# A change to a kernel

A Trainium2 kernel in Tile. Each change is traced through the code before it is run; then its result is given, and at the end why.

## The inputs

From the reference program:

~~~python
D_MODEL = 2048
BATCH = 1
SEQ = 256
DEPTH = 2
HEAD_DIM = 128
MIX_WIDTH = D_MODEL
GDN_HEADS = MIX_WIDTH // (2 * HEAD_DIM)
GDN_WIDTH = GDN_HEADS * HEAD_DIM
LRU_WIDTH = MIX_WIDTH - GDN_WIDTH
LRU_BLOCK = HEAD_DIM
LRU_BLOCKS = LRU_WIDTH // LRU_BLOCK
FOX_HEADS = MIX_WIDTH // (2 * HEAD_DIM)
FOX_WIDTH = FOX_HEADS * HEAD_DIM
MOBA_HEADS = (MIX_WIDTH - FOX_WIDTH) // HEAD_DIM
MOBA_WIDTH = MOBA_HEADS * HEAD_DIM
CONV_WIDTH = 4
GDN_CHUNK = 64
LRU_C = 8.0
FOX_Q_BLOCK = 128
MOBA_BLOCK = 256
MOBA_TOPK = 3
MOBA_Q_CHUNK = 16
ROPE_THETA = 500000.0
ROPE_DIM = HEAD_DIM // 4
D_FF = ((8 * D_MODEL + 3 * 256 - 1) // (3 * 256)) * 256
NORM_EPS = 1e-6
N_EVEN = (DEPTH + 1) // 2
N_ODD = DEPTH // 2
AB_SIZES = (GDN_WIDTH, GDN_WIDTH, GDN_WIDTH, GDN_WIDTH, GDN_HEADS, GDN_HEADS, LRU_WIDTH, LRU_WIDTH)
AB_IN = 4 * GDN_WIDTH + 2 * GDN_HEADS + 2 * LRU_WIDTH
CD_SIZES = (FOX_WIDTH, FOX_WIDTH, FOX_WIDTH, FOX_HEADS, MOBA_WIDTH, MOBA_WIDTH, MOBA_WIDTH)
~~~

The reference program's inputs, by name, type and shape:

~~~text
x: float32 [1, 256, 2048]
ab_norm: float32 [1, 2048]
ab_w_in: float32 [1, 2048, 6160]
ab_conv_qkv: float32 [1, 4, 3072]
ab_a_log: float32 [1, 8]
ab_dt_bias: float32 [1, 8]
ab_out_norm: float32 [1, 128]
ab_lru_conv_w: float32 [1, 4, 1024]
ab_lru_conv_b: float32 [1, 1024]
ab_lru_wa: float32 [1, 8, 128, 128]
ab_lru_ba: float32 [1, 1024]
ab_lru_wx: float32 [1, 8, 128, 128]
ab_lru_bx: float32 [1, 1024]
ab_lru_lambda: float32 [1, 1024]
ab_w_out: float32 [1, 2048, 2048]
cd_norm: float32 [1, 2048]
cd_w_in: float32 [1, 2048, 6152]
cd_f_bias: float32 [1, 8]
cd_w_out: float32 [1, 2048, 2048]
ffn_norm: float32 [2, 2048]
ffn_w_gate: float32 [2, 2048, 5632]
ffn_w_up: float32 [2, 2048, 5632]
ffn_w_down: float32 [2, 5632, 2048]
final_norm: float32 [2048]
~~~

## The kernel

This version passes the check below. Parts that the changes do not touch are left out, as marked.

~~~python
import concourse.bass as bass
from concourse import mybir
from concourse.mybir import dt
F32, F32R, I32 = dt.float32, dt.float32r, dt.int32
AF = mybir.ActivationFunctionType
ALU = mybir.AluOpType
AX = mybir.AxisListType
PSUM = bass.MemoryType.PSUM
D = 2048
T = 256
NK = D // 128
NH = 8
FF = 5632
NJ = FF // 128
NB = FF // 512
# ... lines 16 to 34 left out
    def tile(self, *a, **k):
        return self.pool.tile(*a, **k)
def body(tc, A, out):
    nc = tc.nc
    PE, S, V, G = nc.tensor, nc.scalar, nc.vector, nc.gpsimd
# ... lines 40 to 43 left out
    res = pool("res", 1)
    wr = pool("wr", 3)
    wh = pool("wh", 4)
    wl = pool("wl", 3)
    acc = pool("acc", 4, space=PSUM)
    msp = pool("msp", 4, space=PSUM)
    mx, ogp, fp = Phase(), Phase(), Phase()
    loads, more, extra, paused, few = [0], [], [0], [0], [5]
# ... lines 52 to 54 left out
        ogp.pool = sub("og" if mixer else "hid", 3 if mixer else 1)
        fp.pool = ogp.pool if mixer else sub("fp", 1)
        mx.pool = sub("mx" if mixer else "fx", 1)
# ... lines 58 to 60 left out
    def ms(shape, name):
        return msp.tile(shape, F32, tag="ms", name=name)
    h = res.tile([128, 2, D], F32, name="h")
    X = res.tile([128, NK, 2, T], F32R, name="X", tag="X")
# ... lines 65 to 73 left out
    tb = {n: tab[:, a:b] for n, (a, b) in TAB.items()}
    cl = {n: col[:, a:b] for n, (a, b) in COL.items()}
    def rsqrt(y, x, tmp):
        V.tensor_scalar(out=tmp.bitcast(I32), in0=x.bitcast(I32), scalar1=1, scalar2=None, op0=ALU.logical_shift_right)
        V.tensor_scalar(out=y.bitcast(I32), in0=tmp.bitcast(I32), scalar1=-1, scalar2=0x5F3759DF,
                        op0=ALU.mult, op1=ALU.add)
# ... lines 80 to 87 left out
        V.scalar_tensor_tensor(out=u, in0=x, scalar=-1.0, in1=x, op0=ALU.mult, op1=ALU.min)
# ... lines 89 to 92 left out
        V.tensor_tensor(out=z, in0=z, in1=u, op=ALU.mult)
        V.tensor_tensor(out=z2, in0=z, in1=z, op=ALU.mult)
        V.tensor_scalar(out=y, in0=z2, scalar1=2.0 / 19, scalar2=2.0 / 17, op0=ALU.mult, op1=ALU.add)
        V.tensor_tensor(out=y, in0=y, in1=z2, op=ALU.mult)
# ... lines 97 to 114 left out
        while what not in done:
# ... lines 116 to 119 left out
    def tick():
        count[0] += 1
        if paused[0]:
            return
        n = 0
        odd = not more and count[0] % 2
        for t in list(tasks)[::turns[0]]:
            if count[0] - t[0] >= t[2] and n < (2 if more else 4) and not (odd and t[2] > 1):
                step(t)
                n += 1
    def load(src):
        loads[0] += 1
        if more and loads[0] > 0 and loads[0] % 7 in (1, 3, 5, 6):
            raw = mx.tile([128, 1024], F32, name="raw4", tag="raw4", bufs=4)
        elif extra[0] and loads[0] > -8 and loads[0] % 5 in (2, 4):
            raw = mx.tile([128, 1024], F32, name="raw4", tag="raw4", bufs=2)
        else:
            raw = wr.tile([128, 1024], F32, name="raw")
        nc.sync.dma_start(raw, src)
        return raw
    def split(raw):
        hi = wh.tile([128, 1024], F32R, name="whi")
        lo = wl.tile([128, 1024], F32R, name="wlo")
# ... lines 143 to 145 left out
    def unit(src):
        return split(load(src))
    def wstat(src, wide=False, mid=None, spare=False):
        n = 2 if wide else 1
        P = ms([128, n, T], "Pw") if spare else acc.tile([128, n, T], F32, name="Pw", tag="acc")
        for u in range(2):
            hi, lo = (t.rearrange("p (k n) -> p k n", n=128) for t in unit(src[u]))
# ... lines 153 to 165 left out
    def first(src, n, w):
        m = T + n * 128
        xw = [h.rearrange("p a b -> p (a b)")] + [ogp.tile([128, 4 * D // 2], F32, name=f"xw{i}", tag="og") for i in range(3)]
        xw = [t[:, 0:4 * m].rearrange("p (k n) -> p k n", n=m) for t in xw]
        Ps = [acc.tile([128, T], F32, name="Pw", tag="acc") for _ in range(n)]
        for a, b in [(k, k + 1) for k in range(6)] + [(k, k + 2) for k in range(6, NK, 2)]:
            nc.sync.dma_start(xw[a // 4][:, a % 4:a % 4 + b - a], src[:, a:b])
            if b == 12:
                nc.sync.dma_start(tab[:, 0:NTAB0], A["tab"][:, 0:NTAB0])
                nc.sync.dma_start(col[:, 16:], A["col"][:, 16:])
        for u in range(NK // 2):
            hi = wh.tile([128, 1024], F32R, name="whi")
            lo = wl.tile([128, 1024], F32R, name="wlo")
            for a, b in [(0, 1), (1, 2)] if u < 3 else [(0, 2)]:
                ks = range(2 * u + a, 2 * u + b)
                for k in ks:
                    x = xw[k // 4][:, k % 4, 0:T]
                    S.activation(X[:, k, 0], x, AF.Copy, scale=w[:, k:k + 1])
                    V.scalar_tensor_tensor(out=X[:, k, 1], in0=x, scalar=w[:, k:k + 1], in1=X[:, k, 0].bitcast(F32),
                                           op0=ALU.mult, op1=ALU.subtract)
                raw = xw[u // 2][:, u % 2 * 2 + a:u % 2 * 2 + b, T:]
                c = slice(512 * a, 512 * b)
                rows = lambda t: t[:, c].rearrange("p (k n) -> p k n", n=n * 128)
                if u == a == 0:
                    V.tensor_copy(rows(hi), raw)
                else:
                    S.copy(rows(hi), raw)
                V.tensor_sub(rows(lo), raw, rows(hi).bitcast(F32))
                for k in ks:
                    for i, P in enumerate(Ps):
                        ws = slice((k % 2 * n + i) * 128, (k % 2 * n + i + 1) * 128)
                        PE.matmul(P, hi[:, ws], X[:, k, 0], start=k == 0, stop=False)
                        PE.matmul(P, hi[:, ws], X[:, k, 1], start=False, stop=False)
                        PE.matmul(P, lo[:, ws], X[:, k, 0], start=False, stop=k == NK - 1)
            if u % 2:
                sq = xw[u // 2][:, :, 0:T]
                tc.keep_in_program_order(S.activation(sq, sq, AF.Square))
        return Ps, [t[:, :, 0:T] for t in xw]
    def squares(sq):
        add = lambda a, b: V.tensor_tensor(out=a, in0=a, in1=b, op=ALU.add)
# ... lines 206 to 213 left out
        P = ms([128, 2], "Prs")
        for t in range(2):
            PE.matmul(P[:, t:t + 1], c[:, 0, t * 128:(t + 1) * 128], tb["ones"][:, 0:1], start=True, stop=True)
        rstd(P)
    def scaled(P, name, scale=1.0, tag="t1", bufs=5):
        a = mx.tile([128, T], F32, name=name, tag=tag, bufs=bufs)
        S.copy(a, P[:, 1])
        V.tensor_tensor(out=a, in0=P[:, 0], in1=a, op=ALU.add)
        if scale == 1.0:
            V.tensor_tensor(out=a, in0=a, in1=nrm["rb"], op=ALU.mult)
        else:
            V.scalar_tensor_tensor(out=a, in0=a, scalar=scale, in1=nrm["rb"], op0=ALU.mult, op1=ALU.mult)
        return a
    def xstat(xk, srcs, tail=0):
        Ps = [acc.tile([128, 512], F32, name=f"Px{t}", tag="acc") for t in range(2)]
        n = len(srcs) * 2
        held = []
        for u, src in enumerate(srcs):
            w = [t.rearrange("p (k n) -> p k n", n=512) for t in unit(src)]
            held.append((u, w))
            if u < len(srcs) - tail:
                todo, held = [(u, w, (0, 1))], []
            elif u < len(srcs) - 1:
                continue
            else:
                todo = [(*x, (t,)) for t in range(2) for x in held]
            for u1, (hi, lo), tt in todo:
                for kk in range(2):
                    k = 2 * u1 + kk
                    x = xk(k)
                    for t in tt:
                        ts = slice(t * 128, (t + 1) * 128)
                        PE.matmul(Ps[t], x[:, 0, ts], hi[:, kk], start=k == 0, stop=False)
                        PE.matmul(Ps[t], x[:, 0, ts], lo[:, kk], start=False, stop=False)
                        PE.matmul(Ps[t], x[:, 1, ts], hi[:, kk], start=False, stop=k == n - 1)
            tick()
        return Ps
    ssp = res.tile([128, 2, 4], F32, name="ssp")
# ... lines 252 to 258 stand in the diff
        if late:
            yield
        for kt in range(4 * g, 4 * g + 4):
            P = ms([128, T], "Pt")
            for t in range(2):
                PE.transpose(P[:, t * 128:(t + 1) * 128], h[:, t, kt * 128:(kt + 1) * 128], tb["ident"])
            S.activation(X[:, kt, 0], P, AF.Copy, scale=w[:, kt:kt + 1])
            V.scalar_tensor_tensor(out=X[:, kt, 1], in0=P, scalar=w[:, kt:kt + 1], in1=X[:, kt, 0].bitcast(F32),
                                   op0=ALU.mult, op1=ALU.subtract)
    def rstd(P=None):
        x = mx.tile([128, 2], F32, name="rx", tag="sm", bufs=12)
        tmp = mx.tile([128, 2], F32, name="rt", tag="sm", bufs=12)
        rs = res.tile([128, 2], F32, name="rs", tag="rs", bufs=2)
        if P is None:
            V.tensor_reduce(out=x, in_=ssp, axis=AX.X, op=ALU.add)
            P = x
        V.tensor_scalar(out=x, in0=P, scalar1=1.0 / D, scalar2=EPS, op0=ALU.mult, op1=ALU.add)
        rsqrt(rs, x, tmp)
        nrm["rs"] = rs
    def rstd_rows():
        rs = nrm["rs"]
        dg = mx.tile([128, 2, 128], F32, name="dg", tag="t1", bufs=few[0])
        P = ms([128, 2, 128], "Prb")
        for t in range(2):
            V.tensor_scalar_mul(dg[:, t], tb["ident"], rs[:, t:t + 1])
            PE.matmul(P[:, t], tb["ones"], dg[:, t], start=True, stop=True)
        rb = res.tile([128, T], F32, name="rb", tag="rb", bufs=1)
        S.copy(rb, P.rearrange("p a b -> p (a b)"))
        nrm["rb"] = rb
    def out_proj(xk, srcs4, then=None, tail=0):
        for g in range(4):
            Ps = xstat(xk, srcs4(g), tail if g == 3 else 0)
            for t in range(2):
                hs = h[:, t, g * 512:(g + 1) * 512]
                V.tensor_tensor(out=hs, in0=Ps[t], in1=hs, op=ALU.add)
            if then:
                then(g)
    def norm_then(w):
        def f(g):
            sumsq(g)
            start(to_x(g, w, late=True))
            if g == 3:
                finish()
        return f
    def halves(t):
        hi = fp.tile([128, 1024], F32R, name="thi", tag="thi", bufs=2)
        lo = fp.tile([128, 1024], F32R, name="tlo", tag="tlo", bufs=2)
        S.copy(hi, t)
        V.tensor_sub(lo, t, hi.bitcast(F32))
        return hi, lo
    def total(a, b, t=None):
        if t is None:
            t = mx.tile([128, 1024], F32, name="T", tag="T", bufs=2)
# ... lines 312 to 318 stand in the diff
        for i, x, y, op in ((0, a21, a22, ALU.subtract), (1, a11, a21, ALU.subtract), (2, c[:, 0], a11, ALU.subtract), (3, a12, c[:, 2], ALU.add)):
            V.tensor_tensor(out=c[:, i], in0=x, in1=y, op=op)
            if 0 < i < 3:
                yield
        S.copy(r[:, 0], c)
        yield
# ... lines 325 to 331 stand in the diff
        def __init__(self, t, n):
            self.t, self.n, self.i = t, n, 0
        def add(self, A, B):
            hi, lo = (t.rearrange("p (k n) -> p k n", n=512) for t in B)
            for kk in range(2):
                xh, xl = A(kk)
                PE.matmul(self.t, xh, hi[:, kk], start=self.i == kk == 0, stop=False)
                PE.matmul(self.t, xh, lo[:, kk], start=False, stop=False)
                PE.matmul(self.t, xl, hi[:, kk], start=False, stop=kk == 1 and self.i == self.n - 1)
            self.i += 1
    def sums():
        return mx.tile([128, 4, 512], F32, name="e", tag="e", bufs=1)
    def ends(M):
        e = sums()
        S.copy(e[:, 0], M[0].t)
        V.tensor_tensor(out=e[:, 1], in0=M[2].t, in1=e[:, 0], op=ALU.add)
        V.tensor_tensor(out=e[:, 2], in0=M[3].t, in1=e[:, 1], op=ALU.add)
        V.tensor_tensor(out=e[:, 1::2], in0=M[1].t.rearrange("p (a n) -> p a n", a=1).to_broadcast([128, 2, 512]),
# ... lines 350 to 415 stand in the diff
            def g(w):
                held.append((i, f, w))
                if len(held) == len(last):
                    for t in range(2):
                        for i1, f1, w1 in sorted(held, key=lambda z: z[0]):
                            f1(w1, (t,))
# ... lines 422 to 464 stand in the diff
        plain = [(i, u) for m in range(nd) if m not in comb for u in (2 * m, 2 * m + 1) for i in range(2)]
        if pairs:
            plain = [plain[j] for k in range(0, len(plain), 4) for j in (k, k + 2, k + 1, k + 3)]
        n, ns = len(plain) // 2, len(comb)
        F = [[Bank(acc.tile([128, 512], F32, name=f"F{t}{i}", tag="acc"), n + (ns if t * i == 0 else 0)) for i in range(2)]
             for t in range(2)]
        M = [Bank(ms([128, 512], f"M{j}"), ns) for j in range(4)] if ns else []
        def xs(k, t):
            return [x(k)[:, j, t * 128:(t + 1) * 128] for j in range(2)]
        def seven(m):
            c = comb[m]()
            cx = lambda i: lambda kk: [c[:, j, i, kk] for j in range(2)]
            q = lambda j, t: lambda kk: xs(4 * m + 2 * j + kk, t)
            b11 = load(src(0, 2 * m))
            M[0].add(q(0, 0), split(b11))
            yield
            b12 = load(src(1, 2 * m))
            t, w = total(b11, b12)
            if more:
                G.dma_start(b12, src(1, 2 * m + 1), accum_op=ALU.add)
            M[1].add(cx(0), w)
            yield
            b22 = load(src(1, 2 * m + 1))
            F[0][1].add(cx(3), split(b22))
            yield
            if not more:
                M[3].add(cx(1), total(b12, b22, b12)[1])
                yield
            t, w = total(t, b22, t)
            M[2].add(cx(2), w)
            yield
            b21 = load(src(0, 2 * m + 1))
            F[0][0].add(q(1, 0), split(b21))
            yield
            F[1][0].add(q(1, 1), total(t, b21, t)[1])
            yield
            if more:
                M[3].add(cx(1), halves(b12))
                yield
        sevens = [s for m in comb for s in [seven(m)] for _ in range(7)]
        trail = trail or (3 if ns == 1 and nd > 3 else 2)
        gaps = max(len(plain) - lead - trail, 1)
        held, e, k = [], None, 0
        for j, (i, u) in enumerate(plain):
            if j in hooks:
                hooks[j]()
            w = unit(src(i, u))
            held.append((i, u, w))
            if j < len(plain) - tail:
                todo, held = [(*held[0], (0, 1))], []
            elif j < len(plain) - 1:
                continue
            else:
                todo = [(*y, (t,)) for t in range(2) for y in sorted(held, key=lambda y: y[0])]
            for i1, u1, w1, tt in todo:
                for t in tt:
                    F[t][i1].add(lambda kk: xs(2 * u1 + kk, t), w1)
            tick()
            while k < len(sevens) and k < (j - lead + 2) * len(sevens) // gaps:
                next(sevens[k])
                k += 1
                if k == len(sevens):
                    e = ends(M)
                paused[0] = not more and k < len(sevens)
# ... lines 529 to 550 stand in the diff
                for P, d in o["P"]:
                    V.tensor_tensor(out=d[:, :, 1], in0=P, in1=d[:, :, 0].bitcast(F32), op=ALU.subtract)
                if want:
                    o["c"] = combine(o["f"])
                    next(o["c"])
            def part():
# ... lines 557 to 663 stand in the diff
        yield
        w = mx.tile([128, NK, 2, n], F32R, name="sw2", tag="t2", bufs=4)
        S.copy(w[:, :, 0], raw)
        V.tensor_sub(w[:, :, 1], raw, w[:, :, 0].bitcast(F32))
        yield
        P = ms([2 * n, 2 * T], "Ps")
        for k in range(NK):
            PE.matmul(P, w[:, k].rearrange("p a b -> p (a b)"), X[:, k].rearrange("p a b -> p (a b)"),
                      start=k == 0, stop=k == NK - 1)
        sp = mx.tile([2 * n, 2, T], F32, name="sp", tag="t2", bufs=4)
        S.copy(sp.rearrange("p a b -> p (a b)"), P)
        yield
        Q = ms([128, 2, n], "Psq")
        e = tb[f"e{n}"][0:2 * n]
        for t in range(2):
            for i in range(2):
                PE.matmul(Q[:, t], sp[:, i, t * 128:(t + 1) * 128], e, start=i == 0, stop=i == 1)
        o = mx.tile([128, 2, n], F32, name="so", tag="so", bufs=1)
        for t in range(2):
            V.tensor_scalar_mul(o[:, t], Q[:, t], nrm["rs"][:, t:t + 1])
        return o
    def conv(P, w, bias=None):
        x = mx.tile([128, T], F32, name="cx", tag="cx", bufs=2)
        if len(P.shape) == 3:
            S.copy(x, P[:, 1])
            V.tensor_tensor(out=x, in0=P[:, 0], in1=x, op=ALU.add)
            P = x
        V.tensor_tensor(out=x, in0=P, in1=nrm["rb"], op=ALU.mult)
        c = mx.tile([128, T], F32, name="cv", tag="cv", bufs=4)
        if bias is None:
            S.activation(c, x, AF.Copy, scale=w[:, 3:4])
        else:
            S.activation(c, x, AF.Identity, scale=w[:, 3:4], bias=bias)
        for i in range(1, 4):
            V.scalar_tensor_tensor(out=c[:, i:], in0=x[:, 0:T - i], scalar=w[:, 3 - i:4 - i], in1=c[:, i:],
                                   op0=ALU.mult, op1=ALU.add)
        return c
    def mixer0():
        W = A["w0w"]
# ... lines 703 to 706 left out
        def gates():
            ba = yield from small_proj(A["w0s"], 16)
# ... lines 709 to 721 left out
            Pc = ms([128, 2, 16], "Pcum")
            PE.matmul(Pc[:, 0], tb["u"], ggf, start=True, stop=True)
            PE.matmul(Pc[:, 1], tb["vm"], ggf, start=True, stop=True)
# ... lines 725 to 736 left out
        HS = mx.tile([128, 8, T], F32, name="HS", tag="hs", bufs=1)
        def lru_tile(n, P, lw):
# ... lines 739 to 741 left out
            Pg = ms([128, 2, T], "Pgate")
# ... lines 743 to 789 left out
        def pair_task(pr):
            hds = (2 * pr, 2 * pr + 1)
            gr, h0 = divmod(hds[0], 4)
# ... lines 793 to 819 left out
            c2, hs = cols[gr][:, :, :, h0:h0 + 2], slice(hds[0], hds[0] + 2)
# ... lines 821 to 886 left out
                V.tensor_scalar_mul(Xi[:, :, 16 * i:16 * i + 16], Xs, tb["half"][:, i:i + 1])
# ... lines 888 to 1001 left out
                V.scalar_tensor_tensor(out=d[:, :, 1], in0=PT, scalar=cl["on"][:, 0:1], in1=d[:, :, 0].bitcast(F32),
                                       op0=ALU.mult, op1=ALU.subtract)
# ... lines 1004 to 1012 left out
        waiting, qks, vals = [], {}, {}
        def convs(n):
            for hd, which, P in [waiting.pop(0) for _ in waiting[:n]]:
# ... lines 1016 to 1022 left out
        def ready():
            rstd_rows()
            start(gates())
        order = [(2 * p + i, which) for p in range(4) for i, which in ((0, 0), (0, 1), (1, 0), (1, 1), (0, 2), (1, 2))]
        tile_of = lambda hd, which: W[16 + 3 * hd + which]
        Ps, sq = first(A["xw"], 4, cl["n0"])
        waiting += [(*o, P) for o, P in zip(order, Ps)]
        start(squares(sq), 1)
        for n, o in enumerate(order[4:]):
            waiting.append((*o, wstat(tile_of(*o), True, mid=ready if n == 1 else None, spare=n < 3)))
# ... lines 1033 to 1043 left out
        lsc.append(ogp.tile([128, 2, 8, T], F32, name="lsc", tag="og"))
# ... lines 1045 to 1064 left out
    def mixer1():
# ... lines 1066 to 1098 left out
        cx = [None, None]
        def combs(m):
            cx[m] = combine_x(X[:, 4 * m:4 * m + 4], cmb[:, m])
        def values(i):
            hooks = ({5: lambda: combs(0), 8: rstd, 11: lambda: start(forget(), 1)}, {})[i]
            F, e = block(lambda c, u: A["w1x"][2 * i + c, u], lambda k: X[:, k],
                         {m: lambda m=m: cx[m] for m in range(1 + i)}, 4, hooks, lead=(7, 2)[i], trail=2, pairs=i == 0)
            rs = nrm["rs"]
            for t in range(2):
                for c in range(2):
                    y = e[:, 2 * t + c]
                    S.activation(y, y, AF.Copy, scale=rs[:, t:t + 1])
                    V.scalar_tensor_tensor(out=vv[:, i, t, c * 512:(c + 1) * 512], in0=F[t][c], scalar=rs[:, t:t + 1], in1=y,
                                           op0=ALU.mult, op1=ALU.add)
        def attend(i, hd, q, k, O):
# ... lines 1114 to 1126 left out
            blocks = (p[:, 0], p[:, 1:3].rearrange("p a b -> p (a b)"))
# ... lines 1128 to 1190 left out
    def first_half(g, twice=False):
        if g is None:
            fo.append(res.tile([128, 3, D], F32, name="fin", tag="X"))
# ... lines 1194 to 1205 left out
    def second_half(add):
# ... lines 1207 to 1217 left out
        def ready(t, g, eng=nc.sync):
            if g < 2:
                S.activation(o[:, t, cs[g]], o[:, t, cs[g]], AF.Copy, scale=y[t])
            else:
                V.scalar_tensor_tensor(out=o[:, t, cs[g]], in0=h[:, t, cs[g]], scalar=y[t], in1=o[:, 2, cs[g]],
                                       op0=ALU.mult, op1=ALU.mult)
            eng.dma_start(out[:, t, cs[g]], o[:, t, cs[g]])
# ... lines 1225 to 1246 left out
    part, pre, xf, yf, zf = (res.tile([128, 2], F32, name=f"fin{i}") for i in range(5))
# ... lines 1248 to 1250 left out
def layout(inputs):
    import numpy as np
    I = {k: np.asarray(v) for k, v in inputs.items()}
# ... lines 1254 to 1270 left out
    first = [w0[:, c:c + 128].reshape(NK, 128, 128).transpose(1, 0, 2) for c in (cols[16], cols[17], cols[19], cols[20])]
# ... lines 1272 to 1301 left out
    half = 16
# ... lines 1303 to 1314 left out
def kernel(**inputs):
# ... lines 1316 to 1321 left out
    A = {n: nc.dram_tensor(f"in_{n}", a.shape, dt.from_np(a.dtype), kind="ExternalInput").ap() for n, a in arrays.items()}
# ... lines 1323 to 1327 left out
~~~

## The check

Each version is built for the chip and then run in the instruction-level simulator with its race detector on. The run must end, and the outputs must be finite and agree with the reference within bounds. A version can fail by a data race, a semaphore race, a deadlock, NaN or inf, wrong values, a read of memory that it has not written, or a refusal by the build. The simulator fills memory that was never written with NaN and refuses most reads of bytes that still belong to an earlier tile. Tile gives a tile its slot at its first write; tiles of one tag take their slots in the order in which the code first writes them, while other ready work may be reordered; a deadlock over slots is found when the kernel is built.

## Change 1, to the kernel above

~~~diff
--- before.py
+++ after.py
@@ -252,7 +252,7 @@
     nrm = {}
     def sumsq(g, *ts):
         for t in ts or range(2):
-            j = (mx.tile([128, 1024], F32, name="junk", tag="T", bufs=2)[:, 0:512] if more else
+            j = (mx.tile([128, 1024], F32, name="junk", tag="a", bufs=1)[:, 0:512] if more else
                  mx.tile([128, 512], F32, name="junk", tag="t2", bufs=4))
             S.activation(j, h[:, t, g * 512:(g + 1) * 512], AF.Square, accum_out=ssp[:, t, g:g + 1])
     def to_x(g, w, late=False):
@@ -312,7 +312,7 @@
         V.tensor_tensor(out=t, in0=a, in1=b, op=ALU.add)
         return t, halves(t)
     def combine(f, r=None):
-        c = mx.tile([128, 4, 2, 128], F32, name="cc4", tag="T", bufs=2)
+        c = mx.tile([128, 4, 2, 128], F32, name="cc4", **(dict(tag="a", bufs=1) if more else dict(tag="T", bufs=2)))
         if r is None:
             r = fp.tile([128, 2, 4, 2, 128], F32R, name="comb", tag="comb", bufs=4)
         a11, a21, a12, a22 = (f[t][:, 2 * j:2 * j + 2] for j in range(2) for t in range(2))
@@ -325,7 +325,7 @@
         V.tensor_tensor(out=r[:, 1], in0=c, in1=r[:, 0].bitcast(F32), op=ALU.subtract)
         return r
     def combine_x(x4, r=None):
-        f = mx.tile([128, 4, T], F32, name="cf", tag="T", bufs=2)
+        f = mx.tile([128, 4, T], F32, name="cf", **(dict(tag="de", bufs=1) if more else dict(tag="T", bufs=2)))
         V.tensor_tensor(out=f, in0=x4[:, :, 0].bitcast(F32), in1=x4[:, :, 1].bitcast(F32), op=ALU.add)
         return run(combine([f[:, :, t * 128:(t + 1) * 128] for t in range(2)], r))
     class Bank:
@@ -350,66 +350,104 @@
                         in1=e[:, 1:3], op=ALU.subtract)
         return e
     class Step:
-        def __init__(self, high, use, unit=None):
-            self.high, self.use, self.unit = high, use, unit
-    def steps(src, x, comb, nd, early, late):
-        ns = len(comb)
-        plain = [(i, u) for m in range(nd) if m not in comb for u in (2 * m, 2 * m + 1) for i in range(2)]
-        n, F, M = len(plain) // 2, {}, {}
-        def bank(t, i):
-            if (t, i) not in F:
-                F[t, i] = Bank(acc.tile([128, 512], F32, name=f"F{t}{i}", tag="acc"), n + (ns if t * i == 0 else 0))
-            return F[t, i]
-        def bank7(j):
-            if j not in M:
-                M[j] = Bank(ms([128, 512], f"M{j}"), ns)
-            return M[j]
-        def xs(k, t):
-            return [x(k)[:, j, t * 128:(t + 1) * 128] for j in range(2)]
-        def high(i, u, b, name):
-            def f():
-                b[name] = load(src(i, u))
-                return b[name]
-            return f
-        def simple(i, u):
+        def __init__(self, fetch, use, ready=None, after=None, unit=None):
+            self.fetch, self.use, self.ready, self.after, self.unit = fetch, use, ready, after, unit
+            self.needs = []
+    class Mix:
+        def __init__(self, src, x, comb, nd, pool, tag, first=False):
+            self.pool, self.tag, self.comb, self.ns = pool, tag, comb, len(comb)
+            self.n = 2 * (nd - self.ns)
+            self.F, self.left = {}, {}
+            self.src, self.x = src, x
+            sevens = [self.seven(m) for m in comb]
+            self.early = [y[i] for i in range(4) for y in sevens]
+            self.direct = [y[i] for i in range(4, 7) for y in sevens]
+            self.plain = [self.simple(i, u, first) for m in range(nd) if m not in comb for u in (2 * m, 2 * m + 1) for i in range(2)]
+            self.after = []
+        def bank(self, t, i):
+            if (t, i) not in self.F:
+                self.F[t, i] = self.pool.tile([128, 512], F32, name=f"F{t}{i}", tag=self.tag)
+                self.left[t, i] = [0, self.ns, self.ns + self.n + self.ns * (t * i == 0)]
+            return self.F[t, i]
+        def add(self, t, i, A, w):
+            P = self.bank(t, i)
+            z = self.left[t, i]
+            hi, lo = (v.rearrange("p (k n) -> p k n", n=512) for v in w)
+            z[0] += 1
+            skip = 0 < z[1] < z[0]
+            for kk in range(2):
+                xh, xl = A(kk)
+                PE.matmul(P, xh, hi[:, kk], start=z[0] == 1 and kk == 0, stop=False, skip_group_check=skip)
+                PE.matmul(P, xh, lo[:, kk], start=False, stop=False, skip_group_check=skip)
+                PE.matmul(P, xl, hi[:, kk], start=False, stop=kk == 1 and z[0] in z[1:], skip_group_check=skip)
+        def xs(self, k, t):
+            return [self.x(k)[:, j, t * 128:(t + 1) * 128] for j in range(2)]
+        def simple(self, i, u, first):
             b = {}
             def use(w, tt=(0, 1)):
                 for t in tt:
-                    bank(t, i).add(lambda kk: xs(2 * u + kk, t), w)
-            return Step(high(i, u, b, "b"), use, (i, use))
-        def seven(m):
+                    self.add(t, i, lambda kk: self.xs(2 * u + kk, t), w)
+            y = Step(lambda: fetch("raw", self.src(i, u), first), use)
+            y.unit = (i, use)
+            return y
+        def seven(self, m):
             b = {}
-            cx = lambda i: lambda kk: [comb[m]()[:, j, i, kk] for j in range(2)]
-            q = lambda j, t: lambda kk: xs(4 * m + 2 * j + kk, t)
-            def first():
-                load_b12()
-                b["t"] = mx.tile([128, 1024], F32, name="T", tag="T", bufs=2)
-                V.tensor_tensor(out=b["t"], in0=b["b11"], in1=b["b12"], op=ALU.add)
+            cx = lambda i: lambda kk: [self.comb[m]()[:, j, i, kk] for j in range(2)]
+            q = lambda j, t: lambda kk: self.xs(4 * m + 2 * j + kk, t)
+            src = self.src
+            def get(name, tag, i, u):
+                def f():
+                    b[name] = fetch(tag, src(i, u))
+                    return b[name]
+                return f
+            def first_sum():
+                V.tensor_tensor(out=b["b11"], in0=b["b11"], in1=b["b12"], op=ALU.add)
                 G.dma_start(b["b12"], src(1, 2 * m + 1), accum_op=ALU.add)
-                return b["t"]
-            def more_of(name):
-                def f():
-                    V.tensor_tensor(out=b["t"], in0=b["t"], in1=b[name], op=ALU.add)
-                    return b["t"]
-                return f
-            load_b12 = high(1, 2 * m, b, "b12")
-            return [Step(high(0, 2 * m, b, "b11"), lambda w: bank7(0).add(q(0, 0), w)),
-                    Step(first, lambda w: bank7(1).add(cx(0), w)),
-                    Step(high(1, 2 * m + 1, b, "b22"), lambda w: bank(0, 1).add(cx(3), w)),
-                    Step(more_of("b22"), lambda w: bank7(2).add(cx(2), w)),
-                    Step(high(0, 2 * m + 1, b, "b21"), lambda w: bank(0, 0).add(q(1, 0), w)),
-                    Step(more_of("b21"), lambda w: bank(1, 0).add(q(1, 1), w)),
-                    Step(lambda: b["b12"], lambda w: bank7(3).add(cx(1), w))]
-        sevens = [y for m in comb for y in seven(m)]
-        plain = [simple(*y) for y in plain]
-        if not sevens:
-            return plain, F, M
-        mid = len(plain) - early - late
-        order = plain[:early]
-        for g in range(mid + 1):
-            order += sevens[g * len(sevens) // (mid + 1):(g + 1) * len(sevens) // (mid + 1)]
-            order += plain[early + g:early + g + 1] if g < mid else plain[early + mid:]
-        return order, F, M
+                return b["b11"]
+            def second_sum():
+                V.tensor_tensor(out=b["b11"], in0=b["b11"], in1=b["b22"], op=ALU.add)
+                return b["b11"]
+            def third_sum():
+                G.dma_start(b["b11"], src(0, 2 * m + 1), accum_op=ALU.add)
+            y = [Step(get("b11", "ha", 0, 2 * m), lambda w: self.add(0, 0, q(0, 0), w)),
+                 Step(get("b12", "hb", 1, 2 * m), lambda w: self.add(0, 1, cx(0), w), first_sum),
+                 Step(get("b22", "hc", 1, 2 * m + 1), lambda w: self.add(1, 1, cx(2), w), second_sum, third_sum),
+                 Step(lambda: b["b12"], lambda w: self.add(1, 0, cx(1), w)),
+                 Step(lambda: b["b22"], lambda w: self.add(0, 1, cx(3), w)),
+                 Step(get("b21", "raw", 0, 2 * m + 1), lambda w: self.add(0, 0, q(1, 0), w)),
+                 Step(lambda: b["b11"], lambda w: self.add(1, 0, q(1, 1), w))]
+            y[1].needs, y[2].needs, y[3].needs, y[6].needs = [y[0]], [y[1]], [y[1]], [y[2]]
+            return y
+        def middle(self):
+            o = {}
+            F = self.F
+            def copy():
+                o["d"] = mx.tile([128, 2, 512], F32, name="de", tag="de", bufs=1)
+                S.copy(o["d"][:, 0], F[0, 0])
+            def sums():
+                d, e = (o["d"][:, j] for j in range(2))
+                V.tensor_tensor(out=d, in0=F[1, 1], in1=d, op=ALU.add)
+                V.tensor_tensor(out=e, in0=F[0, 1], in1=d, op=ALU.subtract)
+            def back():
+                S.copy(F[0, 1], o["d"][:, 1])
+            def last():
+                d, e = (o["d"][:, j] for j in range(2))
+                V.tensor_tensor(out=F[1, 1], in0=e, in1=F[1, 0], op=ALU.subtract)
+                V.tensor_tensor(out=F[1, 0], in0=F[1, 0], in1=d, op=ALU.add)
+            n = self.ns
+            return [(self.early[n - 1], 1, copy), (self.early[3 * n - 1], 1, sums), (self.early[3 * n - 1], 2, back),
+                    (self.early[4 * n - 1], 1, last)]
+    count_first = [0]
+    def fetch(tag, src, first=False):
+        if first:
+            count_first[0] += 1
+            tag = ("raw", "ha", "raw", "hb", "raw", "hc")[count_first[0] % 6]
+        if tag == "raw":
+            raw = wr.tile([128, 1024], F32, name="raw")
+        else:
+            raw = mx.tile([128, 1024], F32, name=tag, tag=tag, bufs=2)
+        nc.sync.dma_start(raw, src)
+        return raw
     def by_halves(last):
         held = []
         def use(y, i, f):
@@ -422,43 +460,53 @@
             return g
         for y in last:
             y.use = use(y, *y.unit)
-    def stream(acts, guard):
-        ready = [y for y in acts if isinstance(y, Step)]
-        at = [0, 0]
+    def stream(order, puts, guard):
+        at = [0, 0, 0]
+        where = {id(y): k for k, y in enumerate(order)}
         g = None
+        def loads_to(n):
+            while at[2] < min(n, len(order)):
+                order[at[2]].raw = order[at[2]].fetch()
+                at[2] += 1
         def ahead(n):
-            while at[0] < min(n + 1, len(ready)):
-                y, k = ready[at[0]], at[0]
-                y.raw = y.high()
+            while at[0] < min(n + 1, len(order)):
+                y, k = order[at[0]], at[0]
+                loads_to(k + 1)
+                for z in y.needs:
+                    low(where[id(z)])
+                if y.ready:
+                    y.raw = y.ready()
                 y.hi = (fp.tile([128, 1024], F32R, name="thi", tag="thi", bufs=2) if k % 6 in (1, 4) else
                         wh.tile([128, 1024], F32R, name="whi"))
                 S.copy(y.hi, y.raw)
                 at[0] += 1
                 if at[0] > 1:
                     low(at[0] - 2)
-            while at[1] < min(n, len(ready)):
+            while at[1] < min(n, len(order)):
                 low(at[1])
         def low(k):
-            if k < at[1]:
-                return
-            y = ready[k]
-            y.lo = (fp.tile([128, 1024], F32R, name="tlo", tag="tlo", bufs=2) if k % 5 in (1, 3) else
-                    wl.tile([128, 1024], F32R, name="wlo"))
-            V.tensor_sub(y.lo, y.raw, y.hi.bitcast(F32))
-            at[1] = k + 1
-        n = 0
-        for y in acts:
-            if isinstance(y, Step):
-                if y is guard[0]:
-                    g = tc.manual_schedule(engines={V.engine, S.engine, PE.engine})
-                    g.__enter__()
-                ahead(n + 1 + 3)
-                y.use((y.hi, y.lo))
-                if y.unit:
-                    tick()
-                n += 1
-            else:
-                y()
+            while at[1] <= k:
+                y, j = order[at[1]], at[1]
+                y.lo = (fp.tile([128, 1024], F32R, name="tlo", tag="tlo", bufs=2) if j % 5 in (1, 3) else
+                        wl.tile([128, 1024], F32R, name="wlo"))
+                V.tensor_sub(y.lo, y.raw, y.hi.bitcast(F32))
+                at[1] += 1
+                if y.after:
+                    y.after()
+        for n, y in enumerate(order):
+            for f in puts.get(n, []):
+                f()
+            if y is guard:
+                g = tc.manual_schedule(engines={V.engine, S.engine, PE.engine})
+                g.__enter__()
+            loads_to(n + 8)
+            ahead(n + 1 + 3)
+            y.use((y.hi, y.lo))
+            if y.unit:
+                tick()
+        for n in sorted(k for k in puts if k >= len(order)):
+            for f in puts[n]:
+                f()
         if g is not None:
             g.__exit__(None, None, None)
     def block(src, x, comb, nd, hooks, tail=0, lead=2, trail=None, pairs=False):
@@ -529,22 +577,22 @@
         return [[y.t for y in f] for f in F], e
     def ffn(L, then, fin=None):
         gu, dn = A[f"gu{L}"], A[f"dn{L}"]
-        cx, ch, acts, guard, left = {}, {}, [], [None], []
-        todo = {}
-        def turned(hid, j, want, soon):
+        cx, ch, blocks = {}, {}, []
+        def turned(Y, hid, j, want):
             o = {}
             def first():
-                a = todo.pop(j)
+                a = o["a"]
                 o["P"] = []
                 for t in range(2):
-                    P = ms([128, 4, 128], "Ph")
+                    P = Y.pool.tile([128, 4, 128], F32, name="Ph", tag=Y.tag)
                     for i in range(4):
-                        PE.transpose(P[:, i], a[:, 2 * t, i * 128:(i + 1) * 128], tb["ident"])
+                        PE.transpose(P[:, i], a[:, t, i * 128:(i + 1) * 128], tb["ident"])
                     o["P"].append((P, hid[:, 4 * j:4 * j + 4, :, t * 128:(t + 1) * 128]))
                 for P, d in o["P"]:
                     S.copy(d[:, :, 0], P)
                 if want:
-                    o["f"] = [a[:, 2 * t + 1].rearrange("p (k n) -> p k n", n=128) for t in range(2)]
+                    f = mx.tile([128, 2, 4, 128], F32, name="f", tag="de", bufs=1)
+                    o["f"] = [f[:, t] for t in range(2)]
                     for t in range(2):
                         S.copy(o["f"][t], o["P"][t][0])
             def second():
@@ -557,107 +605,90 @@
                 next(o["c"])
             def last():
                 ch[j] = run(o["c"])
-            put = {2: first, 3: second}
-            if want:
-                put.update({8: part, 14: part, **({19: last} if soon else {})})
-            return put, [last] if want and not soon else []
-        def spread(order, put):
-            for n, y in enumerate(order):
-                acts.extend(put.get(n, []))
-                acts.append(y)
-        def values(hid, j, F, M, ns):
-            o = {}
+            return o, [(3, first), (4, second)] + ([(6, part), (8, part), (9, last)] if want else [])
+        def values(Y, hid, j, want):
             rs = lambda t: nrm["rs"][:, t:t + 1]
-            def bank_sums():
-                o["a"] = ends(M) if ns else sums()
+            o, later = turned(Y, hid, j, want)
+            def gate():
+                o["a"] = mx.tile([128, 2, 512], F32, name="a", tag="a", bufs=1)
+                for t in range(2):
+                    S.activation(o["a"][:, t], Y.F[t, 0], AF.Silu, scale=rs(t))
+            def product():
+                for t in range(2):
+                    v = o["a"][:, t]
+                    V.scalar_tensor_tensor(out=v, in0=Y.F[t, 1], scalar=rs(t), in1=v, op0=ALU.mult, op1=ALU.mult)
+            return [(Y.plain[-1], 0, gate), (Y.plain[-1], 1, product)] + [(Y.plain[-1], *z) for z in later]
+        def residual(Y, p):
             def half(i):
                 def f():
                     for t in range(2):
-                        v = o["a"][:, 2 * t + i]
-                        if ns:
-                            V.tensor_tensor(out=v, in0=F[t, i].t, in1=v, op=ALU.add)
-                        S.activation(v, v if ns else F[t, i].t, AF.Copy if i else AF.Silu, scale=rs(t))
+                        hs = h[:, t, (2 * p + i) * 512:(2 * p + i + 1) * 512]
+                        V.tensor_tensor(out=hs, in0=Y.F[t, i], in1=hs, op=ALU.add)
                 return f
-            def product():
-                a = o["a"]
-                V.tensor_tensor(out=a[:, 0::2], in0=a[:, 1::2], in1=a[:, 0::2], op=ALU.mult)
-                todo[j] = a
-            return bank_sums, half(0), half(1), product
-        def residual(p, F, M):
-            o = {}
-            def bank_sums():
-                o["e"] = ends(M)
-                left[:] = [o["e"]]
-                for t in range(2):
-                    et = o["e"][:, 2 * t:2 * t + 2].rearrange("p a n -> p (a n)")
-                    V.tensor_tensor(out=et, in0=h[:, t, 1024 * p:1024 * (p + 1)], in1=et, op=ALU.add)
-            def half(i):
-                def f():
-                    for t in range(2):
-                        V.tensor_tensor(out=h[:, t, (2 * p + i) * 512:(2 * p + i + 1) * 512], in0=F[t, i].t,
-                                        in1=o["e"][:, 2 * t + i], op=ALU.add)
-                return f
-            return bank_sums, half(0), half(1)
-        b, late, turn, rest, next_rest = 0, None, None, [], []
+            return [(Y.plain[-1], 0, half(0)), (Y.plain[-1], 1, half(1))]
+        hid = ogp.tile([128, 16, 2, T], F32R, name="hid", tag="hid")
+        b, events = 0, []
         for groups, down in (((0, 2, 2, 2), (2, 2)), ((2, 2, 2, 2), (2, 2)), ((2, 2, 2), (1, 1))):
             piece = len(groups)
-            hid = ogp.tile([128, 16, 2, T], F32R, name="hid", tag="hid")
             for j in range(piece + 2):
-                put = {}
-                add = lambda n, *f: put.setdefault(n, []).extend(f)
-                if late:
-                    add(1, late)
-                for n, f in (turn or {}).items():
-                    add(n, f)
-                add(2, *rest)
-                late, turn, rest = None, None, next_rest
-                next_rest = []
+                space = (msp, "ms") if len(blocks) % 2 else (acc, "acc")
                 if j < piece:
-                    ns = groups[j]
-                    order, F, M = steps(lambda i, u, b=b: gu[b, u, i], lambda k: X[:, k],
-                                        {m: lambda m=m: cx[m] for m in range(ns)}, 4, 3, 3)
-                    if b == 0:
-                        add(5, lambda: cx.update({0: combine_x(X[:, 0:4])}))
-                        add(8, rstd)
-                        add(10, lambda: cx.update({1: combine_x(X[:, 4:8])}))
-                    if b == 1:
-                        guard[0] = order[0]
-                    bs, h0, h1, late = values(hid, j, F, M, ns)
-                    turn, next_rest = turned(hid, j, j < max(down), j + 1 < max(down))
+                    Y = Mix(lambda i, u, b=b: gu[b, u, i], lambda k: X[:, k], {m: lambda m=m: cx[m] for m in range(groups[j])}, 4,
+                            *space, first=b == 0)
+                    Y.after = values(Y, hid, j, j < max(down))
                     b += 1
                 else:
                     p = j - piece
-                    end = b == NB and p == 1
-                    if b == NB and fin:
-                        if p == 0:
-                            add(6, lambda: then(None))
-                        for q in range(4 if p else 0):
-                            add(q + 1, lambda q=q: then(q, True))
-                    order, F, M = steps(lambda i, u, u0=2 * (b - piece), p=p: dn[2 * p + i, u0 + u], lambda k, hid=hid: hid[:, k],
-                                        {m: lambda m=m: ch[m] for m in range(down[p])}, piece, 3, 3)
-                    bs, h0, h1 = residual(p, F, M)
-                    if end and fin:
-                        by_halves(order[-3:])
-                        add(6, lambda: then(0))
-                        add(9, lambda: then(1))
-                        h0 = h1 = None
-                    elif end:
-                        add(0, lambda: then(0), lambda: then(1))
-                n = len(order)
-                add(n - 2, bs)
-                if h0:
-                    add(n - 1, h0)
-                spread(order, put)
-                if h1:
-                    acts.append(h1)
-        stream(acts, guard)
+                    Y = Mix(lambda i, u, u0=2 * (b - piece), p=p: dn[2 * p + i, u0 + u], lambda k: hid[:, k],
+                            {m: lambda m=m: ch[m] for m in range(down[p])}, piece, *space)
+                    Y.after = residual(Y, p)
+                blocks.append(Y)
+        if fin:
+            Y.after = []
+            by_halves(Y.plain[-3:])
+        order, tail = [], []
+        for Y in blocks:
+            e = list(Y.early)
+            r = -(-len(e) // len(tail)) if tail else 0
+            while e or tail:
+                order += e[:r] + tail[:1]
+                e, tail = e[r:], tail[1:]
+            cut = len(Y.plain) - 4 * (Y is not blocks[-1])
+            d, body, tail = list(Y.direct), Y.plain[:cut], Y.plain[cut:]
+            Y.first = (d + body + tail)[0]
+            while d or body:
+                order += d[:2] + body[:1]
+                d, body = d[2:], body[1:]
+            events += (Y.middle() if Y.ns else []) + Y.after
+        where = {id(y): k for k, y in enumerate(order)}
+        puts = {}
+        put = lambda k, *f: puts.setdefault(k, []).extend(f)
+        for y, w, f in events:
+            put(where[id(y)] + 1 + w, f)
+        p0 = [where[id(y)] for y in blocks[0].plain]
+        put(p0[5], lambda: cx.update({0: combine_x(X[:, 0:4])}))
+        put(p0[8], rstd)
+        put(p0[10], lambda: cx.update({1: combine_x(X[:, 4:8])}))
+        Z, Y = blocks[-2:]
+        q = where[id(Y.first)]
+        if fin:
+            put(where[id(Z.first)] + 4, lambda: then(None))
+            for i in range(4):
+                put(q - 5 + i, lambda i=i: then(i, True))
+            put(q + 3, lambda: then(0))
+            put(q + 5, lambda: then(1))
+        else:
+            put(q + 2, lambda: then(0), lambda: then(1))
+        stream(order, puts, blocks[1].early[0])
         if not fin:
             then(2)
             then(3)
             return
-        e = left.pop()
         with tc.manual_schedule(engines={V.engine, S.engine}):
-            fin(lambda t, i: V.tensor_tensor(out=h[:, t, (2 + i) * 512:(3 + i) * 512], in0=F[t, i].t, in1=e[:, 2 * t + i], op=ALU.add))
+            def add(t, i):
+                hs = h[:, t, (2 + i) * 512:(3 + i) * 512]
+                V.tensor_tensor(out=hs, in0=Y.F[t, i], in1=hs, op=ALU.add)
+            fin(add)
     def small_proj(src, n):
         raw = mx.tile([128, NK, n], F32, name="sraw", tag="t1", bufs=few[0])
         nc.sync.dma_start(raw, src)
~~~

### Trace

1. The hunks in order.
   - `sumsq`: junk moves from tag `T` (2 slots) to `a` (1 slot) when `more` is set.
   - `combine`: `cc4` moves from `T` to `a`. `combine_x`: `cf` moves from `T` to `de`, 1 slot.
   - `Step`, `steps`: replaced by `Step` with `fetch/use/ready/after/needs`, the class `Mix` and `fetch`. `Mix` keeps early products in the four `F` banks. `fetch` uses tag `raw` in `wr` and tags `ha`, `hb`, `hc` in `mx`, 2 slots each.
   - `stream`: loads run 8 steps ahead, high halves 4 ahead, and `puts` places events by position.
   - `ffn`: blocks alternate between `acc` and `msp`. `order` is built by interleaving the last four plain steps of one block with the early steps of the next. `values` and `residual` read the banks directly.
   - tail of `ffn`: `fin(add)` adds `Y.F[t, i]` to `h`.

2. Algebra of `middle`. Early steps leave F00=M0, F01=M1, F11=M2, F10=M3. The old `ends` gives e0=M0, e1=M1-(M0+M2), e2=M0+M2+M3, e3=M1-(M0+M2+M3). The new code forms d=M0+M2 and e=M1-d, copies e into F01, sets F11=e-M3, then F10=M3+d. The four match. `last` reads `F[1, 0]` for F11 before it overwrites it. This closes.

3. Do later matmuls add onto values that VectorE and ScalarE wrote? The Trainium skill's PSUM page says those engines leave the written-bits alone, and that a matmul without the first flag adds where the bit is set. Each `F` is [128,512] fp32, a whole bank, and `start=z[0] == 1 and kk == 0` occurs once per bank. All 512 columns were written early, so the bits are set. For F00 with ns=2, n=4, `left` is [0,2,8]: 2 early adds, 2 direct, 4 plain. F11 gets 2+4=6. Counts agree.

4. Space in the FFN phase. Gone are `raw4` at 4 x 4096 = 16384 bytes per partition, `T` at 8192 and `e` at 8192: 32768. New are `ha`, `hb`, `hc` at 6 x 4096 = 24576, `a` 4096 and `de` 4096: 32768. `f` is 2*4*128*4 = 4096 bytes and fits `de`. There is no growth from these tags, assuming the left-out lines give `more` four `raw4` slots as the printed `load` does.

5. Build `order` for the first blocks. Block 0 has `groups[0]`=0, so `comb` is empty and `plain` has 4*2*2 = 16 steps, with no early or direct steps. `cut = len(Y.plain) - 4` = 12: positions 0 to 11 hold plain[0..11], and `tail` is plain[12..15]. Block 1 has ns=2, hence 8 early steps, and `r` = ceil(8/4) = 2. `order += e[:r] + tail[:1]` gives:
   - 12: e0 (b11, m=0), 13: e1 (b11, m=1), 14: plain[12]
   - 15: e2 (b12), 16: e3 (b12), 17: plain[13]
   - 18: e4 (b22), 19: e5 (b22), 20: plain[14]
   - 21: e6, 22: e7, 23: plain[15]
   - 24, 25: d0, d1; 26: body; 27, 28: d2, d3; 29: body; 30, 31: d4, d5, the y[6] steps.

6. Do the middle events fall before the direct steps? Copy is at 13+2=15, sums at 19+2=21, back at 22, last at 22+2=24. The `puts` of 24 run before step 24's `use`, which is the first direct add to F01. This closes for ns=2. For ns=1 the interleave is e0 t0 e1 t1 e2 t2 e3 t3, and `last` lands at 8, equal to the first direct step; it closes too.

7. Which tags do block 0's loads take? `fetch("raw", ..., first)` with `first` true does `count_first[0] += 1` and picks `("raw", "ha", "raw", "hb", "raw", "hc")[count_first[0] % 6]`. plain[0] has count 1: `ha`. plain[2]: `hb`. plain[4]: `hc`. plain[6], count 7: `ha`. plain[8], count 9: `hb`. plain[12], count 13, 13 % 6 = 1: `ha`. plain[14], count 15, 15 % 6 = 3: `hb`. `loads_to` fetches strictly in `order`, so the first writes of tag `ha` are plain[0], plain[6], e0, e1, plain[12].

8. Can plain[12] get a slot? `ha` has `bufs=2`. After plain[0] and plain[6] are released, e0 and e1 fill both slots, and plain[12] needs one of them back. The accesses of e0's tile `b["b11"]` are its high copy and low subtract, `first_sum` (in place), `second_sum` (in place), the accumulating DMA of `third_sum`, and finally step y[6], `Step(lambda: b["b11"], ...)`, which copies and subtracts it at position 30. All of these are the same tile, so it is released only after position 30's high and low. For e1 it is position 31.

9. Could position 30 run before position 14, so that the wait resolves? Position 14 takes `whi` (14 % 6 = 2), written by `S.copy(y.hi, y.raw)`, which needs plain[12]'s load. Position 30 also takes `whi` (30 % 6 = 0). Tiles of one tag are first written in code order, so position 30's high half cannot be written until position 14's is. That waits for the `ha` load, which waits for position 30's read. The cycle closes even without the manual schedule. Does `guard` loosen it? It begins at `blocks[1].early[0]`, position 12. By then `ahead` has traced high halves up to position 15, so position 14's copy lies outside, while position 30's is inside and in program order. It gives no way round the `whi` order.

10. Is an earlier release possible through renaming? `first_sum` and `second_sum` return `b["b11"]`, the same tile, and no new tile is made before y[6]. The answer is no.

11. Tag `hb` is a second instance: plain[2], plain[8], e2, e3, plain[14]. The b12 tiles of e2 and e3 are last read by y[3] at positions 21 and 22, while plain[14] sits at position 20. Position 20 uses `whi` (20 % 6 = 2) and so does position 21 (21 % 6 = 3), so the same order binds them. Tag `hc` has no load in the tail, since counts 14 and 16 are `raw`.

12. Do later block boundaries repeat it? There `first=b==0` is false, so plain steps always take `raw` in `wr`, whose reads follow load order. `ha`, `hb`, `hc` then hold two tiles per block, and y[6] of a block comes before the next block's e0. Those boundaries close.

13. The `de` tag with one slot: block 1's middle uses it until 24, block 0's `f` is written at 27, its `combine` ends at 33, and block 2's copy comes after 34. The `a` tag: block 0's gate is at 24, and `first` at 27 reads it before `cc4` takes the slot at 29 or later. Both close.

14. Ranking. The algebra, the accumulation flags, event positions and space hold. The fault is in block 0's load tags: its thirteenth load takes `ha` behind two b11 tiles that stay live until steps ordered after it, and the same happens with `hb`. It depends on slot order alone and holds on every schedule, so the forecast is a deadlock over slots, found while the kernel is built.

Verdict before the run: it deadlocks (chance of passing: 4 in 100).

### Result

The version deadlocked.

~~~text
DeadlockException: Deadlock detected!
Tile fin_19092 (needed by I-19093, InstDMACopy from kernel.py::1225) is waiting for a slot of tag 'X' of pool 'res' (bufs=1); all of that tag's slots are held by X_77.
Tile ha_4788 (needed by I-4789, InstDMACopy from kernel.py::449) is waiting for a slot of tag 'ha' (without tag= or offset=, a tile's tag is its name) of pool 'fx' (bufs=2); all of that tag's slots are held by ha_4752, ha_4770.
Tile hb_4923 (needed by I-4924, InstDMACopy from kernel.py::449) is waiting for a slot of tag 'hb' (without tag= or offset=, a tile's tag is its name) of pool 'fx' (bufs=2); all of that tag's slots are held by hb_4822, hb_4840.
Tile raw_5019 (needed by I-5020, InstDMACopy from kernel.py::449) is waiting for a slot of tag 'raw' (without tag= or offset=, a tile's tag is its name) of pool 'wr' (bufs=3); all of that tag's slots are held by raw_4868, raw_4967, raw_5007.
Tile hc_5237 (needed by I-5238, InstDMACopy from kernel.py::449) is waiting for a slot of tag 'hc' (without tag= or offset=, a tile's tag is its name) of pool 'fx' (bufs=2); all of that tag's slots are held by hc_4886, hc_4908.
If the tiles on a line above must be live at the same time, raise bufs= for their tag or give some of them another tag.
  line 1355, in kernel: with _tile.TileContext(nc) as tc:
~~~

## Trying a fix

Steps 7 to 11 already found this. ha_4788, which matches plain[12], waits on ha_4752 and ha_4770, the two b11 tiles; hb_4923, matching plain[14], waits on hb_4822 and hb_4840. The four interleaved tail loads of the first block must use raw, in both layers.

~~~diff
--- before.py
+++ after.py
@@ -363,5 +363,5 @@
             self.early = [y[i] for i in range(4) for y in sevens]
             self.direct = [y[i] for i in range(4, 7) for y in sevens]
-            self.plain = [self.simple(i, u, first) for m in range(nd) if m not in comb for u in (2 * m, 2 * m + 1) for i in range(2)]
+            self.plain = [self.simple(i, u, first and u < 2 * nd - 2) for m in range(nd) if m not in comb for u in (2 * m, 2 * m + 1) for i in range(2)]
             self.after = []
         def bank(self, t, i):
~~~

With nd=4 only u=6 and u=7 change: plain[12] to plain[15] take raw, whose reads follow load order. The other 12 loads use each of ha, hb and hc twice, all before e0. Since 12 % 6 = 0, a second call repeats the pattern. No slot is added, so space is unchanged. The remaining risk is a fault hidden until now: PSUM slots, in-order waits in the manual schedule, or a race. Chance of passing: 66 in 100.

The patched version passed the check.

The run confirms that moving plain[12] and plain[14] off `ha` and `hb` cures the deadlock, and no second fault showed; the patched version was not run on a chip. "must use raw" is too strong: in this call it is enough that plain[12] and plain[14] do not queue behind the held b11, b12 and b22 tiles, and plain[13] and plain[15] had `raw` already. The patch gives up two load places and keeps the rest of the change. The clause on both layers was not tested alone. By the printed count, a second call of the unpatched `ffn` starts at 17: its plain[12] takes `hc`, ahead of e4 and e5 and so harmless, and its plain[14] takes `ha` behind e0 and e1, which is the same fault.

## Why change 1 failed

The deciding rule is the check's stated one: tiles of one tag are first written in code order. A wait for a slot closes into a cycle when all slots of the tag are held by tiles whose last reads stand behind the waiting load. Before the change `steps` put the first sum into a fresh `T` tile, so `b11` was let go early, and the seven steps of one `m` ended before the next began, so one `b12` at a time was held long.

On a chip. The build stops while the instructions are being ordered, so no program exists and nothing reaches a chip.

The trace in hindsight. The forecast was right. Steps 7 to 9 decided it.

Step 1 is false in "loads run 8 steps ahead": `loads_to(n + 8)` stops at position n + 7, seven steps ahead.

Step 11 is false in "so the same order binds them": position 22 gives 22 % 6 = 4 and takes `thi`. It follows 20 through the guarded order, and through `wlo`, since 20 % 5 = 0 and 22 % 5 = 2. Its statement that `hc` has no load in the tail holds for the first call only: in a second call plain[12] has count 29, and 29 % 6 = 5 picks `hc`.

Step 12 is false in "two tiles per block": the last piece's `down` blocks, (1, 1), hold one.

Step 13 is false in "at 29 or later": `second` runs at 23+1+4 = 28 and its `next(o["c"])` writes `cc4` there, still after 27.

Step 8's list of accesses leaves out the high and low halves of `y[1]` and `y[2]`, which also read `b11`; its conclusion stands. Step 9 tested only position 30; 31 takes `thi` and is held by the guard's ScalarE order, which the step did not use. Its claim that the cycle closes without the guard still holds: positions 19 and 22 take both `thi` slots, and their low halves take `wlo` behind position 14's. Step 4 leaned on left-out lines for `more`.

The failing run settled the slot doubts about `ha` and `hb`. The patched version leaves the algebra, the accumulation flags and the event positions as they were, and its pass bears them out in the simulator.

To carry over. When loads rotate over tags shared with long-lived tiles and steps of two blocks are interleaved, list each tag's first writes in order. Then check, for every load that waits for a slot, that at least one tile holding a slot of its tag has no last access behind that load, by data, through another tag, a fixed engine order or otherwise.
